# A change to a kernel

A Trainium2 kernel in raw Bass. Each change is traced through the code before it is run; then its result is given, and at the end why.

## The inputs

From the reference program:

~~~python
D_MODEL = 1024
BATCH = 1
SEQ = 1024
DEPTH = 1
DEC_BATCH = 1
DEC_SEQ = 64
PAST_LEN = 512
CHUNK = 64
D_MIX = D_MODEL
D_CONV = D_MIX // 4
D_ATT = D_MIX // 2
D_SC = D_MIX - D_CONV - D_ATT
N_HEADS_B = 8
HEAD_DIM_B = D_ATT // N_HEADS_B
CONV_A_WIDTH = 31
CONV_C_WIDTH = 3
BAND_CHUNKS = 8
BAND_PAST = BAND_CHUNKS * CHUNK
REL_CLIP = 128
N_REL = 2 * REL_CLIP + 1
N_MEM = 256
N_HEADS_X = 4
HEAD_DIM_X = D_MODEL // N_HEADS_X
D_FF = 4 * D_MODEL
EPS = 1e-6
NEG = -1e30
IN_COLS = 2 * D_CONV + 3 * D_ATT + 3 * D_SC
SPLITS = (D_CONV, 2 * D_CONV, 2 * D_CONV + D_ATT, 2 * D_CONV + 2 * D_ATT, 2 * D_CONV + 3 * D_ATT,
          2 * D_CONV + 3 * D_ATT + D_SC, 2 * D_CONV + 3 * D_ATT + 2 * D_SC)
kernel_name = 'hybrid_streaming_encoder_step'
~~~

The reference program's inputs, by name, type and shape:

~~~text
x_prompt: float32 [1, 1024, 1024]
x_sample: float32 [1, 64, 1024]
cache_conv_a: float32 [1, 1, 30, 256]
cache_band_k: float32 [1, 1, 512, 8, 64]
cache_band_v: float32 [1, 1, 512, 8, 64]
cache_conv_c: float32 [1, 1, 2, 256]
cache_mem_k: float32 [1, 1, 256, 4, 256]
cache_mem_v: float32 [1, 1, 256, 4, 256]
mem_prompt: float32 [1, 256, 1024]
norm_mix: float32 [1, 1024]
w_in: float32 [1, 1024, 2816]
conv_a_w: float32 [1, 31, 256]
conv_a_b: float32 [1, 256]
ln_a_g: float32 [1, 256]
ln_a_b: float32 [1, 256]
q_norm: float32 [1, 64]
k_norm: float32 [1, 64]
rel_bias: float32 [1, 8, 257]
conv_c_w: float32 [1, 3, 256]
out_norm: float32 [1, 1024]
w_out: float32 [1, 1024, 1024]
norm_x: float32 [1, 1024]
norm_mem: float32 [1, 1024]
w_xq: float32 [1, 1024, 1024]
w_xk: float32 [1, 1024, 1024]
w_xv: float32 [1, 1024, 1024]
xq_norm: float32 [1, 256]
xk_norm: float32 [1, 256]
w_xo: float32 [1, 1024, 1024]
norm_ff: float32 [1, 1024]
w_up: float32 [1, 1024, 4096]
w_down: float32 [1, 4096, 1024]
~~~

## The kernel

This version passes the check below. Parts that the changes do not touch are left out, as marked.

~~~python
from contextlib import ExitStack
import numpy as np
import concourse.bass as bass
from concourse import mybir
F32 = mybir.dt.float32
F32R = mybir.dt.float32r
ACT = mybir.ActivationFunctionType
ALU = mybir.AluOpType
AX = mybir.AxisListType
P = 128
D = 1024
KT = D // P
SEQ, DEC = 1024, 64
NCH = 3
CH = 364
T = NCH * CH
TOK = SEQ + DEC
# ... lines 18 to 23 left out
BC = [(0, 384, (0, 1, 2)), (384, 768, (3, 4, 5)), (768, T, (6, 7, 8))]
# ... lines 25 to 35 left out
HC = 272
HT = 544
N_PAIR = 15
N_PROD = 7 * N_PAIR
IN_ORDER = [0, 2, 1, 3, 18, 20, 16, 19, 21, 17] + list(range(4, 16))
TAPS = {4: 4, 5: 3, 6: 3, 7: 5, 8: 3, 9: 3, 10: 6, 11: 5, 12: 4, 13: 5, 14: 6, 15: 5, 16: 5, 17: 5}
class Semaphores:
    def __init__(self, sem):
# ... lines 44 to 148 left out
        self.x_pv = sem("x_pv")
        self.x_ohi = sem("x_ohi")
        self.x_olo = sem("x_olo")
        self.o_pad = sem("o_pad")
        self.y1_in = sem("y1_in")
        self.y2_out = sem("y2_out")
        self.y2_in = sem("y2_in")
        self.w_inx0 = sem("w_inx0")
        self.w_inx1 = sem("w_inx1")
        self.t_x = sem("t_x")
        self.t_f = sem("t_f")
        self.t_hi = sem("t_hi")
        self.t_lo = sem("t_lo")
        self.sp_sum = sem("sp_sum")
        self.sp_hi = sem("sp_hi")
        self.sp_lo = sem("sp_lo")
        self.prod = sem("prod")
        self.p_copy = sem("p_copy")
        self.u_add = sem("u_add")
        self.u_rel = sem("u_rel")
        self.u_sq = sem("u_sq")
        self.h_sq = sem("h_sq")
        self.h_out0 = sem("h_out0")
# ... lines 172 to 177 stand in the diff
        self.d_lo = sem("d_lo")
# ... lines 179 to 184 stand in the diff
class CrossOperands:
    def __init__(self, Q, KV):
        self.Q, self.KV = Q, KV
def build(nc, xT, memT, slabs, params, rbrev, ctxa, ctxc, kcT, vc, mkcT, mvc,
          o_y, o_ca, o_cc, o_k, o_v, o_kc, o_vc, o_mk, o_mv):
    ctx = ExitStack()
    with ctx:
        base = (nc.sbuf_base + 31) // 32 * 32
        TB = 4 * T
        A0, B0, Y0, W0 = base, base + 16 * TB, base + 32 * TB, base + 40 * TB
        R0 = W0 + 3 * 8192
        def at(name, shape, dt, off):
            return nc.alloc_sbuf_tensor_at(name, shape, dt, offset=off, align_bytes=16)
        def sem(name):
            return ctx.enter_context(nc.semaphore(name))
        A = [at("A_hi", [P, KT * T], F32R, A0), at("A_lo", [P, KT * T], F32R, A0 + 8 * TB)]
        B = [at("B_hi", [P, KT * T], F32R, B0), at("B_lo", [P, KT * T], F32R, B0 + 8 * TB)]
        Y = at("Y", [P, KT * T], F32, Y0)
        RAW = at("w_raw", [P, 2, D], F32, W0)
        WH = at("w_hi", [P, 2, D], F32R, W0 + 8192)
        WL = at("w_lo", [P, 2, D], F32R, W0 + 16384)
        TT = at("square", [P, T], F32, R0)
        RSTD = at("rstd", [P, T], F32, R0 + TB)
# ... lines 208 to 257 left out
        PT = [[at(f"pt_{n}{r}", [P, 4, 256], F32R, W0 + 4096 * (2 * r + x)) for x, n in enumerate(("hi", "lo"))]
# ... lines 259 to 274 left out
        for h, (q0, kv0) in enumerate(((B0 + 2 * TB, B0 + 10 * TB), (A0 + 8 * TB, A0 + 12 * TB), (A0, A0 + 4 * TB))):
# ... lines 276 to 279 left out
        CX, XR = CX + CX[1:2], XR + XR[1:2]
        XPT = [at("xpt_hi", [P, 2, 512], F32R, W0 + 8192), at("xpt_lo", [P, 2, 512], F32R, W0 + 8192 + 4096)]
        XS = at("x_scores", [P, 2, 2, NMEM], F32, W0 + 16384)
        HID = TT
        TH = [at(f"t{i}_hi", [P, 4, HT], F32R, B0 + 2 * i * TB) for i in range(4)]
        TL = [at(f"t{i}_lo", [P, 4, HT], F32R, B0 + (8 + 2 * i) * TB) for i in range(4)]
        TF = [at(f"t{i}_raw", [P, 4, HT], F32, B0 + (8 + 2 * i) * TB) for i in range(4)]
        TX = {i: at(f"x1{i}_scaled", [P, 4, HT], F32, B0 + 2 * i * TB) for i in (1, 3)}
        WQ = [at("wq_hi", [P, 4, 512], F32R, W0 + 8192), at("wq_lo", [P, 4, 512], F32R, W0 + 16384)]
        RAWX = at("w_raw_x", [P, 2, D], F32, Y0)
        SW = at("w_sum", [P, 4, 512], F32, Y0 + 8192)
        TMP = at("prod_tmp", [P, 3, HT], F32, Y0 + 16384)
        HST = at("hid_stage", [P, 2, SEQ + DEC], F32, Y0 + 22912)
        HD = [B, A]
        HR = [at("hid_raw_b", [P, KT * T], F32, B0 + 8 * TB), at("hid_raw_a", [P, KT * T], F32, A0 + 8 * TB)]
        hid_d = nc.dram_tensor("hid_d", [32, P, TOK], F32, kind="Internal").ap()
        y2_d = nc.dram_tensor("y2_d", [KT, P, T], F32, kind="Internal").ap()
        def y(i):
            return Y[:, i * T:(i + 1) * T]
        Y4, Y5 = y(4), y(5)
        PS = ctx.enter_context(nc.psum_tensor("ps", [P, 8, 512], F32))
        s = Semaphores(sem)
        w_in = [s.w_in0, s.w_in1]
# ... lines 303 to 309 stand in the diff
            return PAR[:, _cols[name] + i:_cols[name] + i + 1]
        def ps_tile(par):
            return PS[:, 3 * par:3 * par + 3, 0:CH]
        def chunks(ap):
            return ap.rearrange("p (c n) -> p c n", n=CH)
        def act_split(e, sl, par, tile_needed):
            e.wait_ge(w_in[par], sl * 8 + (16 - 8 * par - 8 * S_IN // 2))
            e.wait_ge(s.tile_done, tile_needed)
            e.activation(WH[:, par], RAW[:, par], ACT.Copy).then_inc(s.w_hi, 1)
        def dve_split(e, sl, par):
            e.wait_ge(s.w_hi, sl + 1)
            e.tensor_tensor(WL[:, par], RAW[:, par], WH[:, par].bitcast(F32), ALU.subtract).then_inc(s.w_lo, 1)
        def act_split_mem(e, i, q):
            e.wait_ge((w_in if q < 2 else w_in_mem)[q % 2], i * 16 + 16)
            e.wait_ge(s.tile_done, i * 4 + (q - 1))
            e.activation(WH[:, q % 2], (RAW if q < 2 else RAWM)[:, q % 2], ACT.Copy).then_inc(s.w_hi, 1)
        def dve_split_mem(e, i, q):
            e.wait_ge(s.w_hi, i * 4 + (q + 1))
            e.tensor_tensor(WL[:, q % 2], (RAW if q < 2 else RAWM)[:, q % 2], WH[:, q % 2].bitcast(F32), ALU.subtract)\
                .then_inc(s.w_lo, 1)
        def act_split2(e, sl, par):
            e.wait_ge(w_in[par], 8 * (sl - par) + 16 - 8 * S_IN // 2)
            e.activation(W2[0][:, par], RAW2[:, par], ACT.Copy).then_inc(s.w_hi, 1)
# ... lines 333 to 335 left out
        def cache_lo(e, j):
            r = AT[j % 2]
            for n, (dst, src) in enumerate(((r.KC, RKC[:, :]), (r.VC, RVC[:, :, :]))):
# ... lines 339 to 356 left out
        def pe_part(e, par, wpar, X, ks, W=None, k0=0, woff=0, first=True, last=True, kwait=None):
            wh, wl = W or (WH, WL)
            for n, k in enumerate(ks):
# ... lines 360 to 362 left out
                for m, (wt, xt) in enumerate(((wh, X[0]), (wh, X[1]), (wl, X[0]))):
                    for c in range(NCH):
                        col = (k0 + k) * T + c * CH
                        ins = e.matmul(PS[:, 3 * par + c, 0:CH], wt[:, wpar, w], xt[:, col:col + CH],
# ... lines 367 to 369 left out
        def pe_tile(e, par, wpar, X, nk=KT, **more):
            pe_part(e, par, wpar, X, range(nk), **more)
# ... lines 372 to 379 left out
        def pe_stat(e, cnt, pairs, rhs, bc_seen):
# ... lines 381 to 384 left out
            for b, t0 in enumerate(BLK):
                for n, src in enumerate(pairs):
# ... lines 387 to 390 left out
        def pe_bcast(e, cnt, src, first_wait=None, chunks=(0, 1, 2)):
# ... lines 392 to 395 left out
            for c in chunks:
                lo, hi, blocks = BC[c]
# ... lines 398 to 405 left out
                for b in blocks:
                    ins = e.transpose(PS[:, bank, BLK[b] - lo:BLK[b] - lo + P], src(b), ID[:, :])
                ins.then_inc(s.bc_done, 1)
                cnt.bc += 1
        def act_bcast(e, cnt, dst):
            for c, (lo, hi, blocks) in enumerate(BC):
                bank = 6 if c == 1 else 7
                e.wait_ge(s.bc_done, cnt.bc + 1)
                e.activation(dst[:, lo:hi], PS[:, bank, 0:hi - lo], ACT.Copy).then_inc(s.bc_used, 1)
# ... lines 415 to 451 left out
        N_XU, N_XQ = 20, 12
        def xblocks(u):
            return 1 if u % 5 == 4 else 2
        def xexps(u):
            return 9 * (u // 5) + 2 * (u % 5)
        def xgroup(u):
            return 3 * (u // 5) + (u % 5) // 2, u % 5 in (1, 3, 4)
        X_SPLIT = {0: ((1, 0), (1, 1)), 1: ((1, 2),), 2: ((1, 3),), 3: ((2, 0),), 4: ((2, 1),), 5: ((2, 2),), 6: ((2, 3),),
                   10: ((3, 0), (3, 1)), 11: ((3, 2),), 12: ((3, 3),)}
        def pair_raw(p):
            return RAW if p % 2 == 0 else RAWX
        def pair_wait(e, p, half):
            if p % 2 == 0:
                e.wait_ge(w_in[half], 448 + 16 * (p // 2 + 1))
            else:
                e.wait_ge(w_inx[half], 16 * (p // 2 + 1))
        def left(p, i):
            raw = pair_raw(p)
            plain = {0: raw[:, 0, 0:512], 3: raw[:, 0, 512:1024], 6: raw[:, 1, 512:1024]}
            return plain[i] if i in plain else SW[:, {1: 0, 2: 1, 4: 2, 5: 3}[i]]
        def bank(p, i):
            return {1: 2, 5: 2, 3: 4}.get(i, 6 if p % 2 == 0 else 0)
        def ps_pair(b):
# ... lines 475 to 483 stand in the diff
            return HST[:, m, n * HT:(n + 1) * HT]
        K_AC, K_O = (6, 7, 0, 1), (2, 3, 4, 5)
        block = ctx.enter_context(nc.Block())
        N_STAT_X = 17
        @block.sync
        def _(sp):
            sp.dma_start(PAR[:, :], params).then_inc(s.params_in, 16)
            for par in range(2):
                sp.dma_start(MR[:, 4 * par:4 * par + 4], memT[4 * par:4 * par + 4].rearrange("k p n -> p k n"))\
                    .then_inc(mem_in[par], 16)
                sp.dma_start(RAW[:, par], slabs[par]).then_inc(w_in[par], 16)
            for par in range(2):
                sp.dma_start(RAWM[:, par], slabs[2 + par]).then_inc(w_in_mem[par], 16)
            with sp.Fori(1, S_IN // 4) as i:
                for q in range(4):
                    sp.wait_ge(s.w_lo, i * 4 + q - 3)
                    sp.dma_start((RAW if q < 2 else RAWM)[:, q % 2],
                                 slabs[bass.ds(i * 4 + q, 1)].rearrange("o p c -> p (o c)"))\
                        .then_inc((w_in if q < 2 else w_in_mem)[q % 2], 16)
            for par in range(2):
                sp.wait_ge(s.w_lo, S_IN + par - 3)
                sp.dma_start(RAW[:, par], slabs[S_IN + par]).then_inc(w_in[par], 16)
            def load(i, buf):
                for par in range(2):
                    sp.wait_ge(s.w_lo, i * 2 + par - 1)
                    sp.dma_start(buf[:, par], slabs[bass.ds(i * 2 + par, 1)].rearrange("o p c -> p (o c)"))\
                        .then_inc(w_in[par], 16)
            with sp.Fori(S_IN // 2 + 1, S_OUT // 2) as i:
                load(i, RAW)
            sp.wait_ge(s.pv_done, 27)
            load(S_OUT // 2, RAW2)
            sp.wait_ge(s.pv_done, N_U)
            load(S_OUT // 2 + 1, RAW)
            def load_kv(h):
                for n, src in enumerate((o_mk[2 * h:2 * h + 2].rearrange("k p n -> p k n"),
# ... lines 519 to 521 left out
                    sp.dma_start(XR[h][:, n].rearrange("p (k n) -> p k n", k=2), src).then_inc(xkv_in[h % 2], 16)
            with sp.Fori(S_OUT // 2 + 2, S_XQ // 2 + 1) as i:
                load(i, RAW)
            sp.wait_ge(s.mem_stored, 32)
            sp.wait_ge(s.tile_done, S_XQ)
            load_kv(0)
            with sp.Fori(S_XQ // 2 + 1, S_XO // 2) as i:
                load(i, RAW)
            sp.wait_ge(s.tile_done, S_XO)
            load_kv(1)
            sp.wait_ge(s.xkv_hi, 2)
            load_kv(2)
            sp.wait_ge(s.xkv_hi, 4)
            sp.wait_ge(s.x_pv, 6)
            load_kv(3)
            sp.wait_ge(s.x_pv, 9)
            load(S_XO // 2, RAW2)
            with sp.Fori(S_XO // 2 + 1, S_UP // 2 + 1) as i:
                load(i, RAW)
            for p in range(N_PAIR):
                if p == 0:
                    sp.wait_ge(s.w_lo, S_UP + 2)
                elif p == 1:
                    sp.wait_ge(s.t_lo, 16)
                    sp.wait_ge(s.y2_out, 16 * KT)
                else:
                    sp.wait_ge(s.sp_lo, 7 * (p - 1))
                for half in range(2):
                    sp.dma_start(pair_raw(p)[:, half], slabs[S_UP + 2 + 2 * p + half])\
                        .then_inc((w_in if p % 2 == 0 else w_inx)[half], 16)
            for d in range(32):
                if d < 2:
                    sp.wait_ge(s.sp_lo, N_PROD)
                else:
# ... lines 556 to 561 stand in the diff
                if k:
                    g.wait_ge(s.x_in, 16 * k)
                g.dma_start(y(k), xT[k]).then_inc(s.x_in, 16)
                if k == 0:
                    g.memset(ID[:, :], 0.0).then_inc(s.zero_ready, 1)
                    g.wait_ge(s.zero_ready, 1)
                    g.affine_select(out=ID[:, :], in_=ID[:, :], compare_op=ALU.not_equal, fill=1.0, base=0,
                                    pattern=[[-1, P]], channel_multiplier=1).then_inc(s.const_ready, 1)
                    g.memset(SEL[:, :], 0.0).then_inc(s.zero_ready, 1)
                    g.wait_ge(s.zero_ready, 2)
                    for n, (ap, value) in enumerate((
                            (ONE[:, :], 1.0), (SEL[0:64, 0:1], 1.0),
                            (SEL[64:128, 1:2], 1.0), (EPSC[:, :], EPS), (ACC[:, :], 0.0))):
                        g.wait_ge(s.const_ready, n + 1)
                        g.memset(ap, value).then_inc(s.const_ready, 1)
            g.wait_ge(s.mk_norm, 8)
            g.dma_start(o_mk.rearrange("k p n -> p k n"), KV[:, 0:8]).then_inc(s.mem_stored, 16)
            g.wait_ge(s.mv_cp, 4)
            g.dma_start(o_mv.rearrange("a p n -> p a n"), VMN[:, :, :]).then_inc(s.mem_stored, 16)
            g.wait_ge(s.stat_done, 3)
            g.dma_start(UE[:, :, CA + SEQ:2 * CA + SEQ], ctxa.rearrange("i p n -> p i n")).then_inc(s.ctx_in, 16)
            for i in range(2):
                g.wait_ge(s.sq_done, 8)
                g.wait_ge(s.a_lo, 8)
# ... lines 586 to 590 left out
            g.tensor_scalar(BX[:, :], BX[:, :], -1.0, 0.0, ALU.mult, ALU.add).then_inc(s.bx_done, 1)
# ... lines 592 to 630 left out
            for j in range(4):
                g.dma_start(o_v[j], QKV[8 + j][:, 512:TOK]).then_inc(s.kv_out, 16)
            g.wait_ge(s.rep_out, 16)
            for j in range(4):
# ... lines 635 to 643 left out
                g.dma_start(o_k[j], QKV[4 + j][:, 512:TOK]).then_inc(s.kv_out, 16)
# ... lines 645 to 654 left out
                    g.wait_ge(s.y1_out, 16 * k)
                g.dma_start(y1_d[k], y(k)).then_inc(s.y1_out, 16)
            g.wait_ge(s.xkv_lo, 2)
            g.wait_ge(s.xq_lo, 2)
            for u in sorted(X_SPLIT):
                for h, part in X_SPLIT[u]:
                    x_lo_part(g, h, part)
            g.wait_ge(s.xq_lo, 8)
            g.wait_ge(s.y1_out, 128)
            for k in range(KT):
                if k:
                    g.wait_ge(s.y1_in, 16 * k)
                g.dma_start(y(k), y1_d[k]).then_inc(s.y1_in, 16)
            for m in range(KT):
                g.wait_ge(s.tile_read, S_XO + m + 1)
                if m:
                    g.wait_ge(s.y2_out, 16 * m)
                g.dma_start(y2_d[m], y(m)).then_inc(s.y2_out, 16)
            for j in range(2):
                g.wait_ge(s.h_sq, j + 1)
                g.dma_start(hid_d[j], HID[:, 0:TOK]).then_inc(h_out[j], 16)
            def hid_store(p, half):
                g.wait_ge(s.u_sq, 4 * p + 3 + half)
# ... lines 678 to 685 stand in the diff
                elif q == 1:
# ... lines 687 to 717 stand in the diff
        def _(e):
            cnt = Count()
            e.wait_ge(s.params_in, 16)
            for half in range(2):
                e.wait_ge(mem_in[half], 16)
                for k in range(4 * half, 4 * half + 4):
                    e.activation(MX[0][:, k * NMEM:(k + 1) * NMEM], MR[:, k], ACT.Copy,
                                 scale=par_col("norm_mem", k)).then_inc(s.mem_hi, 1)
                e.wait_ge(w_in[half], 16)
                e.activation(WH[:, half], RAW[:, half], ACT.Copy).then_inc(s.w_hi, 1)
            e.activation(MSQ[:, :, :], MR[:, :, :], ACT.Square).then_inc(s.mem_sq, 1)
            def x_hi(k):
                e.wait_ge(s.x_in, k * 16 + 16)
                e.wait_ge(s.params_in, 16)
                e.activation(A[0][:, bass.ds(k * T, T)], Y[:, bass.ds(k * T, T)], ACT.Copy,
                             scale=PAR[:, bass.ds(k + _cols["norm_mix"], 1)]).then_inc(s.a_hi, 1)
            act_split_mem(e, 0, 2)
            e.wait_ge(s.stat_done, 1)
            e.wait_ge(s.const_ready, 6)
            e.activation(CKR[:, 0:2], PS[:, 6, 0:4:2], ACT.Sqrt, bias=EPSC[:, :], scale=1.0 / D)\
                .then_inc(s.stat_read, 1)
            cnt.stat += 1
            e.wait_ge(s.bc_done, 1)
# ... lines 741 to 1011 left out
            def xo_hi(q):
                h, g = divmod(q, 3)
                e.wait_ge(s.x_pv, q + 1)
                for d in range(2):
                    lo, c, w = (512 * g, 0, 512) if g < 2 else (SEQ, 64, 64)
                    col = (2 * h + d) * T + lo
# ... lines 1018 to 1051 left out
            def t_hi(k):
                for n, i in enumerate((0, 2, 1, 3)):
# ... lines 1054 to 1058 left out
            def prod_copy(q):
# ... lines 1060 to 1062 left out
                e.wait_ge(s.prod, q + 1)
                if p:
                    e.wait_ge(s.u_add, 3 * (p - 1) + (1, 2, 3)[i])
                e.activation(halves(TMP[:, i]), ps_pair(bank(p, i)), ACT.Copy).then_inc(s.p_copy, 1)
            def left_hi(q):
                p, i = divmod(q, 7)
                if q < 2:
                    e.wait_ge(s.tile_done, S_UP + 1)
                elif q < 4:
                    e.wait_ge(s.tile_done, S_UP + 2)
                else:
                    e.wait_ge(s.prod, q - 3)
                if i in (0, 3):
                    pair_wait(e, p, 0)
                elif i == 6:
                    pair_wait(e, p, 1)
                else:
                    e.wait_ge(s.sp_sum, 4 * p + {1: 1, 2: 2, 4: 3, 5: 4}[i])
                e.activation(WQ[0][:, q % 4], left(p, i), ACT.Copy).then_inc(s.sp_hi, 1)
            def hid_square(q):
                p, i = divmod(q, 7)
                if i < 3:
                    return
                e.wait_ge(s.u_rel, 4 * p + i - 2)
# ... lines 1087 to 1093 stand in the diff
                par = (d + 1) % 2
                e.wait_ge(w_in[par], 448 + 128 + 16 * (d // 2 + 1))
                if d < 2:
                    e.wait_ge(s.prod, N_PROD - 1 + d)
                else:
                    e.wait_ge(s.d_done, d - 1)
                e.activation(WH[:, par], RAW[:, par], ACT.Copy).then_inc(s.d_hi, 1)
            quad_scaled(0)
            quad_scaled(1)
            t_hi(0)
            quad_scaled(2)
            act_root(e, cnt, D)
            t_hi(1)
            quad_scaled(3)
            act_bcast(e, cnt, RSTD)
            t_hi(2)
            hidden_std(0)
            t_hi(3)
            left_hi(0)
            hidden_std(1)
            for q in range(1, N_PROD):
                if q >= 4:
                    prod_copy(q - 4)
                left_hi(q)
                if q >= 5:
                    hid_square(q - 5)
            for q in range(N_PROD - 5, N_PROD):
# ... lines 1121 to 1134 stand in the diff
                if KT + d < 32:
                    hid_hi(KT + d)
        @block.vector
        def _(e):
            cnt = Count()
            e.wait_ge(s.params_in, 16)
            for half in range(2):
                for k in range(4 * half, 4 * half + 4):
                    e.wait_ge(s.mem_hi, k + 1)
                    sl = slice(k * NMEM, (k + 1) * NMEM)
                    e.scalar_tensor_tensor(MX[1][:, sl], MR[:, k], par_col("norm_mem", k), MX[0][:, sl].bitcast(F32),
                                           ALU.mult, ALU.subtract).then_inc(s.mem_lo, 1)
                dve_split(e, half, half)
            e.wait_ge(s.mem_sq, 1)
            e.tensor_reduce(MSUM[:, :], MSQ[:, :, :].rearrange("p k n -> p n k"), AX.X, ALU.add).then_inc(s.mem_sum, 1)
            def x_lo(k):
                e.wait_ge(s.a_hi, k + 1)
                e.scalar_tensor_tensor(A[1][:, bass.ds(k * T, T)], Y[:, bass.ds(k * T, T)],
                                       PAR[:, bass.ds(k + _cols["norm_mix"], 1)],
                                       A[0][:, bass.ds(k * T, T)].bitcast(F32), ALU.mult, ALU.subtract)\
                    .then_inc(s.a_lo, 1)
            def add_sq(n):
                e.wait_ge(s.sq_done, n + 1)
                e.tensor_tensor(ACC[:, :], ACC[:, :], TT[:, :], ALU.add).then_inc(s.acc_done, 1)
# ... lines 1159 to 1189 left out
            def evac(i, dst):
                e.wait_ge(s.tile_done, S_IN + i + 1)
                e.wait_ge(s.bc_used, 4)
                e.tensor_tensor(chunks(dst), ps_tile(i % 2), chunks(RSTD[:, :]), ALU.mult).then_inc(s.tile_read, 1)
# ... lines 1194 to 1198 left out
            for i in (6, 7):
                e.memset(y(i)[:, TOK:T], 0.0).then_inc(s.pad_ready, 1)
# ... lines 1201 to 1216 left out
            def glu(i):
# ... lines 1218 to 1222 left out
                e.tensor_tensor(UE[:, i, 2 * CA + SEQ:UEW], y(2)[:, SEQ:TOK], y(3)[:, SEQ:TOK], ALU.mult)\
# ... lines 1224 to 1232 left out
            def conv_taps(n):
                for _ in range(n):
# ... lines 1235 to 1240 left out
                    if j == 0:
                        e.tensor_scalar(CAV[:, h], UE[:, h, j:j + CAW], w, par_col("conv_a_b", h), ALU.mult, ALU.add)\
                            .then_inc(s.conv_step, 1)
                    elif j < CA:
                        e.wait_ge(s.conv_step, tap[0] - 1)
                        e.scalar_tensor_tensor(CAV[:, h], UE[:, h, j:j + CAW], w, CAV[:, h], ALU.mult, ALU.add)\
                            .then_inc(s.conv_step, 1)
                    else:
# ... lines 1249 to 1252 left out
                        for lo, n_, src in ((0, SEQ, 0), (SEQ, DEC, SEQ + CA)):
                            e.scalar_tensor_tensor(y(h)[:, lo:lo + n_], UE[:, h, j + src:j + src + n_], w,
                                                   CAV[:, h, src:src + n_], ALU.mult, ALU.add)\
                                .then_inc(s.conv_step, 1)
                    tap[0] += 1
            def conv_c(i, out):
                for j in range(3):
# ... lines 1260 to 1266 left out
                    else:
                        e.wait_ge(s.c3_done, 3 * i + j)
                        e.scalar_tensor_tensor(out[:, 0:T - CC], src, w, out[:, 0:T - CC], ALU.mult, ALU.add)\
                            .then_inc(s.c3_done, 1)
            def group_sum(n):
                e.wait_ge(s.g_sq, 2 * n + 2)
                e.tensor_tensor(TT[:, :], TT[:, :], Y4, ALU.add).then_inc(s.g_sum, 1)
            for i in range(4, 22):
# ... lines 1275 to 1286 left out
                elif i in (5, 8):
# ... lines 1288 to 1292 left out
                    e.tensor_tensor(y(c)[:, 2 * CC + SEQ:T], a[:, SEQ:TOK], b[:, SEQ:TOK], ALU.mult)\
                        .then_inc(s.uc_done, 1)
                    conv_c(c, a)
                elif i in (6, 9):
# ... lines 1297 to 1303 left out
                    e.tensor_tensor(y(6 + c)[:, SEQ:TOK], b[:, SEQ:TOK], a[:, SEQ + CC:T - CC], ALU.mult)\
# ... lines 1305 to 1330 left out
                if i == 20:
# ... lines 1332 to 1338 left out
                    for h in range(2):
                        e.wait_ge(s.ya_sig, h + 1)
                        e.scalar_tensor_tensor(y(h), y(h), par_col("ln_a_b", h), SGM[h][:, :], ALU.add, ALU.mult)\
# ... lines 1342 to 1345 left out
            def heads_nrm(dst, gain, done, c):
                lo, hi, _ = BC[c]
                e.wait_ge(s.bc_done, cnt.bc + 1)
                e.scalar_tensor_tensor(dst[:, lo:hi], dst[:, lo:hi], gain, PS[:, 6 if c == 1 else 7, 0:hi - lo],
# ... lines 1350 to 1372 left out
            def biased(n):
# ... lines 1374 to 1379 left out
                for h in range(2):
                    m = 2 * (n % 2) + h
                    e.tensor_tensor_reduce(
                        out=SS[n % 2][:, h, 0:cols], in0=PS[:, 2 * h:2 * h + 2].rearrange("p a b -> p (a b)")[:, 0:cols],
                        in1=BIAS[j % 2][:, h, off:off + cols], scale=1.0, scalar=3e38, op0=ALU.add, op1=ALU.min,
# ... lines 1385 to 1404 left out
            for i in range(2, 6):
                e.memset(y(i)[:, TOK:T], 0.0).then_inc(s.pad_ready, 1)
            e.wait_ge(s.gq_ready, 2)
            def o_add(i):
                e.wait_ge(s.o_sq, i + 1)
                e.wait_ge(s.o_sum, i - 1)
                e.tensor_tensor(OS[0][:, :], OS[0][:, :], OS[1][:, :], ALU.add).then_inc(s.o_sum, 1)
# ... lines 1412 to 1418 left out
            def ya_norm(chunks):
                for c in chunks:
                    lo, hi, _ = BC[c]
                    e.wait_ge(s.bc_done, cnt.bc + 1)
                    for h in range(2):
                        ins = e.scalar_tensor_tensor(y(h)[:, lo:hi], y(h)[:, lo:hi], par_col("out_norm", h),
                                                     PS[:, 6 if c == 1 else 7, 0:hi - lo], ALU.mult, ALU.mult)
# ... lines 1426 to 1473 left out
            def residual(t0, i, par, norm, src_in, acc0):
# ... lines 1475 to 1477 left out
                ym = Y[:, bass.ds(m * T, T)]
                e.tensor_tensor(chunks(ym), ps_tile(par), chunks(ym), ALU.add).then_inc(s.tile_read, 1)
                e.wait_ge(s.a_hi, m + (acc0 + 1))
                e.wait_ge(s.tile_read, m + (t0 + 1))
                e.scalar_tensor_tensor(A[1][:, bass.ds(m * T, T)], ym, PAR[:, bass.ds(m + _cols[norm], 1)],
# ... lines 1483 to 1486 left out
                e.tensor_tensor(ACC[:, :], ACC[:, :], TT[:, :], ALU.add).then_inc(s.acc_done, 1)
# ... lines 1488 to 1494 left out
            def xevac(i):
# ... lines 1496 to 1499 left out
                e.tensor_tensor(chunks(y(i)), ps_tile(i % 2), chunks(RSTD[:, :]), ALU.mult).then_inc(s.tile_read, 1)
            def xq_nrm(h, chunks):
                e.wait_ge(s.xs_sq, 2 * h + 2)
                for c in chunks:
                    lo, hi, _ = BC[c]
# ... lines 1505 to 1507 left out
                    for k in range(2):
                        ins = e.scalar_tensor_tensor(y(2 * h + k)[:, lo:hi], y(2 * h + k)[:, lo:hi],
                                                     GQ[:, 1 + k:2 + k], PS[:, 6 if c == 1 else 7, 0:hi - lo],
# ... lines 1511 to 1513 left out
            def xmin(u):
# ... lines 1515 to 1519 left out
                e.tensor_reduce(MIN[:, m:m + nb], PS[:, u % 2, 0:nb * NMEM].rearrange("p (b k) -> p b k", k=NMEM),
                                AX.X, ALU.min).then_inc(s.x_min, 1)
# ... lines 1522 to 1535 left out
            for i in range(8):
# ... lines 1537 to 1540 left out
                if i % 2:
# ... lines 1542 to 1548 left out
                    e.tensor_tensor(XSQ[0][:, :], XSQ[0][:, :], XSQ[1][:, :], ALU.add).then_inc(s.xs_sum, 1)
# ... lines 1550 to 1562 left out
            def xo_lo(q):
                h, g = divmod(q, 3)
                for d in range(2):
                    lo, c, w = (512 * g, 0, 512) if g < 2 else (SEQ, 64, 64)
                    col = (2 * h + d) * T + lo
# ... lines 1568 to 1572 left out
            for u in range(N_XU):
# ... lines 1574 to 1586 left out
                if u == 8:
                    for X in B:
# ... lines 1589 to 1591 left out
                        e.memset(X[:, :].bitcast(F32).rearrange("p (k t) -> p k t", t=T)[:, :, TOK:T], 0.0)\
# ... lines 1593 to 1607 left out
            def relu_std(j):
# ... lines 1609 to 1611 left out
                e.scalar_tensor_tensor(chunks(HID[:, :]), ps_tile(j % 2), 0.0, chunks(RSTD[:, :]),
                                       ALU.max, ALU.mult).then_inc(s.tile_read, 1)
            def t_raw(k):
                lo, hi = slice(0, HT), slice(HT, 2 * HT)
                g1, g2 = par_col("norm_ff", k), par_col("norm_ff", k + 4)
                e.wait_ge(s.t_x, 2 * k + 1)
                e.scalar_tensor_tensor(TF[0][:, k], y(k)[:, hi], g1, TX[1][:, k], ALU.mult, ALU.subtract)\
                    .then_inc(s.t_f, 1)
                e.wait_ge(s.t_x, 2 * k + 2)
                e.scalar_tensor_tensor(TF[2][:, k], y(k + 4)[:, hi], g2, TX[3][:, k], ALU.mult, ALU.subtract)\
                    .then_inc(s.t_f, 1)
                e.wait_ge(s.t_f, 4 * k + 1)
                e.scalar_tensor_tensor(TF[1][:, k], y(k + 4)[:, hi], g2, TF[0][:, k], ALU.mult, ALU.subtract)\
                    .then_inc(s.t_f, 1)
                e.wait_ge(s.t_f, 4 * k + 3)
                e.scalar_tensor_tensor(TF[3][:, k], y(k + 4)[:, lo], g2, TF[1][:, k], ALU.mult, ALU.subtract)\
                    .then_inc(s.t_f, 1)
            def t_lo(k):
                for n, i in enumerate((0, 2, 1, 3)):
# ... lines 1631 to 1633 left out
            def left_sum(q):
# ... lines 1635 to 1637 left out
                if i == 1:
# ... lines 1639 to 1642 left out
                    e.tensor_tensor(SW[:, 0], a21, a22, ALU.add).then_inc(s.sp_sum, 1)
# ... lines 1644 to 1656 left out
            def combine(q):
# ... lines 1658 to 1664 left out
                if i < 6:
                    t = {3: 0, 4: 1, 5: 2}[i]
                    e.wait_ge(s.p_copy, 3 * p + t + 1)
                    e.tensor_tensor(halves(hid_half(i)), ps_pair(bank(p, i)), halves(TMP[:, t]), ALU.add)\
                        .then_inc(s.u_add, 1)
                else:
                    e.scalar_tensor_tensor(halves(hid_half(i)), ps_pair(bank(p, i)), 0.0, halves(RSTD[:, 0:HT]),
# ... lines 1672 to 1680 left out
            def hid_lo(t):
                q, k = divmod(t, KT)
                sl = slice(k * T, k * T + TOK)
                e.wait_ge(s.h_hi, t + 1)
                e.tensor_tensor(HD[q % 2][1][:, sl], HR[q % 2][:, sl], HD[q % 2][0][:, sl].bitcast(F32), ALU.subtract)\
                    .then_inc(s.h_lo, 1)
            def down_lo(d):
                par = (d + 1) % 2
                e.wait_ge(s.d_hi, d + 1)
                e.tensor_tensor(WL[:, par], RAW[:, par], WH[:, par].bitcast(F32), ALU.subtract).then_inc(s.d_lo, 1)
            t_raw(0)
            t_raw(1)
            t_lo(0)
            t_raw(2)
            dve_recip(e, cnt)
            cnt.bc += 3
            t_lo(1)
            t_raw(3)
            e.wait_ge(s.bc_used, cnt.used(cnt.bc))
            relu_std(0)
            t_lo(2)
            t_lo(3)
            left_sum(1)
            left_lo(0)
            relu_std(1)
            for q in range(1, N_PROD):
                if q >= 4:
                    combine(q - 4)
                if q + 1 < N_PROD:
                    left_sum(q + 1)
                left_lo(q)
# ... lines 1712 to 1740 stand in the diff
            e.wait_ge(s.const_ready, 6)
            def mem_tile(par, first=False):
                for k in range(KT):
                    if first:
                        e.wait_ge(s.mem_lo, k + 1)
                    for m, (wt, xt) in enumerate(((WH, MX[0]), (WH, MX[1]), (WL, MX[0]))):
                        ins = e.matmul(PS[:, 3 * par, 0:NMEM], wt[:, par, k * P:(k + 1) * P],
                                       xt[:, k * NMEM:(k + 1) * NMEM],
                                       start=(k == 0 and m == 0), stop=(k == KT - 1 and m == 2))
                ins.then_inc(s.tile_done, 1)
            e.wait_ge(s.w_lo, 1)
            mem_tile(0, first=True)
            e.wait_ge(s.mem_sum, 1)
            for b in range(2):
                ins = e.matmul(PS[:, 6, 2 * b:2 * b + 2], MSUM[:, b * P:(b + 1) * P], ONE[:, :], start=True, stop=True)
            ins.then_inc(s.stat_done, 1)
            cnt.stat += 1
            e.wait_ge(s.ck_rc, 1)
            for b in range(2):
                ins = e.transpose(PS[:, 7, b * P:(b + 1) * P], CKC[:, b:b + 1].to_broadcast([P, P]), ID[:, :])
            ins.then_inc(s.bc_done, 1)
            cnt.bc += 1
            e.wait_ge(s.w_lo, 2)
            mem_tile(1)
# ... lines 1765 to 1859 left out
            def scores(n):
# ... lines 1861 to 1869 left out
                q0 = P * b if b < 8 else TOK - P
# ... lines 1871 to 1875 left out
                for K, k0, w, bank in parts:
                    for m, (qx, kx) in enumerate(((0, 0), (1, 0), (0, 1))):
# ... lines 1878 to 1896 left out
            def values(n):
# ... lines 1898 to 1904 left out
                for kt in range(tiles):
# ... lines 1906 to 1908 left out
                    for m, (vx, px) in enumerate(((0, 0), (0, 1), (1, 0))):
# ... lines 1910 to 1937 left out
            for n in range(N_U):
# ... lines 1939 to 1953 left out
                if n in (27, 28):
# ... lines 1955 to 1957 left out
                    pe_bcast(e, cnt, crc, rc_wait(n_rc), chunks=(0, 1) if n == 27 else (2,))
# ... lines 1959 to 1994 left out
            for h in range(3):
                xq_tile(2 * h + 2)
                if h:
                    pe_bcast(e, cnt, crc, chunks=(2,))
# ... lines 1999 to 2001 left out
                pe_bcast(e, cnt, crc, rc_wait(n_rc), chunks=(0, 1))
            def xscores(u):
# ... lines 2004 to 2013 left out
                for b in range(xblocks(u)):
                    q0 = P * (2 * p + b) if p < 4 else TOK - P
                    steps = [(k, qx, kx) for k in range(2) for qx, kx in ((0, 0), (1, 0), (0, 1))]
                    for n, (k, qx, kx) in enumerate(steps):
# ... lines 2018 to 2031 left out
            def xvalues(q):
# ... lines 2033 to 2042 left out
                for d in range(2):
                    steps = [(k, vx, px) for k in range(2) for vx, px in ((0, 0), (0, 1), (1, 0))]
                    for n, (k, vx, px) in enumerate(steps):
# ... lines 2046 to 2053 left out
            pe_bcast(e, cnt, crc, chunks=(2,))
# ... lines 2055 to 2096 left out
            def right(i, x, k, c):
                if i in (0, 3, 5):
                    k0, n0 = {0: (0, 0), 3: (4, 0), 5: (4, 1)}[i]
                    col = (k0 + k) * T + n0 * HT + c * HC
                    return A[x][:, col:col + HC]
                t = {1: 0, 2: 1, 4: 2, 6: 3}[i]
                return (TH, TL)[x][t][:, k, c * HC:(c + 1) * HC]
            def product(q):
# ... lines 2105 to 2126 left out
                elif i == 5:
                    e.wait_ge(s.p_copy, 3 * p + 2)
                else:
                    e.wait_ge(s.u_add, 3 * p + 2)
                b = bank(p, i)
                for k in range(4):
                    if p == 0 and i in (1, 2, 4, 6):
                        e.wait_ge(s.t_lo, 4 * k + {1: 1, 4: 2, 2: 3, 6: 4}[i])
                    for m, (wx, xx) in enumerate(((0, 0), (0, 1), (1, 0))):
                        for c in range(2):
                            ins = e.matmul(PS[:, b + c, 0:HC], WQ[wx][:, q % 4, k * P:(k + 1) * P], right(i, xx, k, c),
                                           start=(i in (0, 1, 3) and k == 0 and m == 0),
                                           stop=(k == 3 and m == 2), skip_group_check=(i in (2, 4, 5, 6)))
                ins.then_inc(s.prod, 1)
            for q in range(N_PROD):
                product(q)
            def down(d):
                q, m = divmod(d, KT)
                par = (d + 1) % 2
                X = HD[q % 2]
                e.wait_ge(s.d_lo, d + 1)
                if d == 0:
                    e.wait_ge(s.u_add, 3 * N_PAIR)
                elif d == 1:
# ... lines 2151 to 2165 stand in the diff
_OUTS = {"o_y": (KT, P, T), "o_ca": (2, 2, P, CA), "o_cc": (2, 2, P, CC), "o_k": (4, P, 576), "o_v": (4, P, 576),
         "o_kc": (4, P, 448), "o_vc": (448, 512), "o_mk": (KT, P, NMEM), "o_mv": (2, P, D)}
def layout(inp):
    f = lambda n: np.asarray(inp[n])
    xT = np.zeros((D, T), np.float32)
    xT[:, :SEQ] = f("x_prompt")[0].T
    xT[:, SEQ:TOK] = f("x_sample")[0].T
    def k1024(w):
        return w.reshape(KT, P, -1, P).transpose(2, 1, 0, 3).reshape(-1, P, D)
    down = f("w_down")[0]
    slabs = np.concatenate([k1024(f("w_xk")[0]), k1024(f("w_xv")[0]), k1024(f("w_in")[0])[IN_ORDER],
                            k1024(f("w_out")[0]), k1024(f("w_xq")[0]), k1024(f("w_xo")[0]), k1024(f("w_up")[0])]
                           + [k1024(down[q * D:(q + 1) * D]) for q in range(4)])
    def cols(v):
        return v.reshape(-1, P).T
    par = np.concatenate([
        cols(f("norm_mix")[0]), cols(f("norm_x")[0]), cols(f("norm_ff")[0]), cols(f("norm_mem")[0]),
        cols(f("out_norm")[0]), cols(f("ln_a_g")[0]), cols(f("ln_a_b")[0]), cols(f("conv_a_b")[0]),
        cols(f("conv_a_w")[0]), cols(f("conv_c_w")[0]), cols(np.tile(f("q_norm")[0], 2)),
        cols(np.tile(f("k_norm")[0], 2)), cols(f("xq_norm")[0]), cols(f("xk_norm")[0])], axis=1)
    a = {
        "xT": xT.reshape(KT, P, T), "memT": f("mem_prompt")[0].T.reshape(KT, P, NMEM), "slabs": slabs, "params": par,
        "rbrev": f("rel_bias")[0][:, ::-1],
        "ctxa": f("cache_conv_a")[0, 0].T.reshape(2, P, CA), "ctxc": f("cache_conv_c")[0, 0].T.reshape(2, P, CC),
# ... lines 2190 to 2194 left out
def returned(o):
    yT = o["o_y"].reshape(D, T)
# ... lines 2197 to 2202 left out
    return tuple(c(x) for x in (
        yT[:, :SEQ].T[None], yT[:, SEQ:TOK].T[None], ca[0][None, None], band(kn[:512]), band(vn[:512]), cc[0][None, None],
# ... lines 2205 to 2216 left out
~~~

## The check

Each version is built for the chip and then run in the instruction-level simulator with its race detector on. The run must end, and the outputs must be finite and agree with the reference within bounds. A version can fail by a data race, a semaphore race, a deadlock, NaN or inf, wrong values, a read of memory that it has not written, or a refusal by the build. The simulator fills memory that was never written with NaN and refuses most reads of bytes that still belong to an earlier tile.

## Change 1, to the kernel above

~~~diff
--- before.py
+++ after.py
@@ -172,6 +172,8 @@
         self.h_out1 = sem("h_out1")
         self.h_in0 = sem("h_in0")
         self.h_in1 = sem("h_in1")
+        self.h_in2 = sem("h_in2")
+        self.h_in3 = sem("h_in3")
         self.h_hi = sem("h_hi")
         self.h_lo = sem("h_lo")
         self.d_hi = sem("d_hi")
@@ -179,6 +181,11 @@
         self.d_done = sem("d_done")
         self.d_read = sem("d_read")
         self.stored = sem("stored")
+        self.d_piece = sem("d_piece")
+        self.d_piece_read = sem("d_piece_read")
+        self.piece_out0 = sem("piece_out0")
+        self.piece_out1 = sem("piece_out1")
+        self.piece_out2 = sem("piece_out2")
 class BandOperands:
     def __init__(self, Q, K, V, KC, VC):
         self.Q, self.K, self.V, self.KC, self.VC = Q, K, V, KC, VC
@@ -303,7 +310,9 @@
         w_in_mem = [s.w_in_mem0, s.w_in_mem1]
         w_inx = [s.w_inx0, s.w_inx1]
         h_out = [s.h_out0, s.h_out1]
-        h_in = [s.h_in0, s.h_in1]
+        h_in = [s.h_in0, s.h_in1, s.h_in2, s.h_in3]
+        piece_out = [s.piece_out0, s.piece_out1, s.piece_out2]
+        PIECES = ((0, CH), (CH, 2 * CH), (2 * CH, TOK))
         mem_in = [s.mem_in0, s.mem_in1]
         xkv_in = [s.xkv_in0, s.xkv_in1]
         def par_col(name, i=0):
@@ -475,9 +484,6 @@
             return PS[:, b:b + 2, 0:HC]
         def halves(ap):
             return ap.rearrange("p (c n) -> p c n", n=HC)
-        def ps_down(d):
-            b = 4 * (d % 2)
-            return PS[:, b:b + 4, 0:HC]
         QUAD = {3: (0, 0), 4: (1, 1), 5: (0, 1), 6: (1, 0)}
         def hid_half(i):
             m, n = QUAD[i]
@@ -556,6 +562,11 @@
                     sp.wait_ge(s.d_lo, d - 1)
                 par = (d + 1) % 2
                 sp.dma_start(RAW[:, par], slabs[S_DN + d]).then_inc(w_in[par], 16)
+            for c, (lo, hi) in enumerate(PIECES):
+                sp.wait_ge(s.d_piece_read, c + 1)
+                sp.dma_start(o_y[KT - 1][:, lo:hi], y(KT - 1)[:, lo:hi]).then_inc(piece_out[c], 16)
+            for c in range(NCH):
+                sp.wait_ge(piece_out[c], 16)
         @block.gpsimd
         def _(g):
             for k in range(KT):
@@ -678,8 +689,8 @@
                 g.dma_start(hid_d[2 * p + 2 + half], HST[:, half]).then_inc(h_out[half], 16)
             def hid_load(t):
                 q, k = divmod(t, KT)
-                if t >= 2:
-                    g.wait_ge(h_in[t % 2], 16 * (t // 2))
+                if t >= 4:
+                    g.wait_ge(h_in[t % 4], 16 * (t // 4))
                 g.wait_ge(h_out[t % 2], 16 * (t // 2 + 1))
                 if q == 0:
                     g.wait_ge(s.prod, 7 * (N_PAIR - 1) + (2, 3, 5, 7)[k // 2])
@@ -687,31 +698,34 @@
                     g.wait_ge(s.prod, N_PROD)
                 else:
                     g.wait_ge(s.d_done, 8 * (q - 1))
-                g.dma_start(HR[q % 2][:, k * T:k * T + TOK], hid_d[t]).then_inc(h_in[t % 2], 16)
+                g.dma_start(HR[q % 2][:, k * T:k * T + TOK], hid_d[t]).then_inc(h_in[t % 4], 16)
             for p in range(N_PAIR - 1):
                 hid_store(p, 0)
                 hid_store(p, 1)
-            for t in range(4):
+            for t in range(6):
                 hid_load(t)
             hid_store(N_PAIR - 1, 0)
-            hid_load(4)
-            hid_load(5)
             hid_load(6)
             hid_load(7)
             hid_store(N_PAIR - 1, 1)
-            for m in range(KT):
+            def y2_load(m):
                 if m == 0:
                     g.wait_ge(s.h_out0, 16 * 16)
                     g.wait_ge(s.h_out1, 16 * 16)
                 else:
                     g.wait_ge(s.y2_in, 16 * m)
                 g.dma_start(y(m), y2_d[m]).then_inc(s.y2_in, 16)
-            for t in range(KT, 32):
+            y2_load(0)
+            y2_load(1)
+            for m in range(2, KT):
+                y2_load(m)
+                hid_load(KT + m - 2)
+            for t in range(2 * KT - 2, 32):
                 hid_load(t)
-            for m in range(KT):
+            for m in range(KT - 1):
                 g.wait_ge(s.d_read, 24 + m + 1)
                 g.dma_start(o_y[m], y(m)).then_inc(s.stored, 16)
-            g.wait_ge(s.stored, 128)
+            g.wait_ge(s.stored, 16 * (KT - 1))
             for q, v in ((s.state_out, 96), (s.mem_stored, 32), (s.cache_out, 32), (s.kv_out, 128)):
                 g.wait_ge(q, v)
         @block.scalar
@@ -1087,7 +1101,7 @@
                 e.activation(hid_half(i), hid_half(i), ACT.Square).then_inc(s.u_sq, 1)
             def hid_hi(t):
                 q, k = divmod(t, KT)
-                e.wait_ge(h_in[t % 2], 16 * (t // 2 + 1))
+                e.wait_ge(h_in[t % 4], 16 * (t // 4 + 1))
                 e.activation(HD[q % 2][0][:, k * T:k * T + TOK], HR[q % 2][:, k * T:k * T + TOK], ACT.Copy)\
                     .then_inc(s.h_hi, 1)
             def down_hi(d):
@@ -1121,14 +1135,20 @@
                 if q > N_PROD - 5:
                     prod_copy(q)
                 hid_square(q)
-                if q == N_PROD - 4:
+                i = q % 7
+                if i == 3:
                     hid_hi(0)
                     hid_hi(1)
-                if q == N_PROD - 2:
+                if i == 4:
                     down_hi(0)
+                    hid_hi(2)
+                if i == 5:
+                    hid_hi(3)
+                    hid_hi(4)
+            hid_hi(5)
             down_hi(1)
-            for t in range(2, KT):
-                hid_hi(t)
+            hid_hi(6)
+            hid_hi(7)
             for d in range(32):
                 if d + 2 < 32:
                     down_hi(d + 2)
@@ -1712,29 +1732,38 @@
                 if q >= 4:
                     relu(q - 4)
             for q in range(N_PROD - 4, N_PROD):
+                i = q % 7
+                if i == 5:
+                    hid_lo(0)
+                    hid_lo(1)
+                    down_lo(0)
+                if i == 6:
+                    hid_lo(2)
+                    hid_lo(3)
                 combine(q)
                 relu(q)
-                if q == N_PROD - 4:
-                    hid_lo(0)
-                    hid_lo(1)
-                if q == N_PROD - 2:
-                    down_lo(0)
+            hid_lo(4)
+            hid_lo(5)
             down_lo(1)
-            for t in range(2, KT):
-                hid_lo(t)
-            for d in range(32):
+            hid_lo(6)
+            hid_lo(7)
+            for d in range(31):
                 m = d % KT
                 e.wait_ge(s.d_done, d + 1)
                 if d < KT:
                     e.wait_ge(s.y2_in, 16 * (m + 1))
                 else:
                     e.wait_ge(s.d_read, d - KT + 1)
-                ym = halves(y(m)[:, 0:TOK])
-                e.tensor_tensor(ym, ps_down(d), ym, ALU.add).then_inc(s.d_read, 1)
+                e.tensor_tensor(chunks(y(m)), ps_tile(d % 2), chunks(y(m)), ALU.add).then_inc(s.d_read, 1)
                 if d + 2 < 32:
                     down_lo(d + 2)
                 if KT + d < 32:
                     hid_lo(KT + d)
+            e.wait_ge(s.d_read, 24)
+            for c, (lo, hi) in enumerate(PIECES):
+                e.wait_ge(s.d_piece, c + 1)
+                e.tensor_tensor(y(KT - 1)[:, lo:hi], PS[:, 3 + c, 0:hi - lo], y(KT - 1)[:, lo:hi], ALU.add)\
+                    .then_inc(s.d_piece_read, 1)
         @block.tensor
         def _(e):
             cnt = Count()
@@ -2151,15 +2180,24 @@
                     e.wait_ge(s.u_rel, 4 * N_PAIR)
                 else:
                     e.wait_ge(s.d_read, d - 1)
-                for k in range(KT):
-                    if m == 0:
-                        e.wait_ge(s.h_lo, 8 * q + k + 1)
-                    for n, (wt, xt) in enumerate(((WH, X[0]), (WH, X[1]), (WL, X[0]))):
-                        for c in range(4):
-                            ins = e.matmul(PS[:, 4 * (d % 2) + c, 0:HC], wt[:, par, k * P:(k + 1) * P],
-                                           xt[:, k * T + c * HC:k * T + (c + 1) * HC],
-                                           start=(k == 0 and n == 0), stop=(k == KT - 1 and n == 2))
-                ins.then_inc(s.d_done, 1)
+                if d < 31:
+                    for k in range(KT):
+                        if m == 0:
+                            e.wait_ge(s.h_lo, 8 * q + k + 1)
+                        for n, (wt, xt) in enumerate(((WH, X[0]), (WH, X[1]), (WL, X[0]))):
+                            for c in range(NCH):
+                                ins = e.matmul(PS[:, 3 * (d % 2) + c, 0:CH], wt[:, par, k * P:(k + 1) * P],
+                                               xt[:, k * T + c * CH:k * T + (c + 1) * CH],
+                                               start=(k == 0 and n == 0), stop=(k == KT - 1 and n == 2))
+                    ins.then_inc(s.d_done, 1)
+                else:
+                    for c in range(NCH):
+                        for k in range(KT):
+                            for n, (wt, xt) in enumerate(((WH, X[0]), (WH, X[1]), (WL, X[0]))):
+                                ins = e.matmul(PS[:, 3 + c, 0:CH], wt[:, par, k * P:(k + 1) * P],
+                                               xt[:, k * T + c * CH:k * T + (c + 1) * CH],
+                                               start=(k == 0 and n == 0), stop=(k == KT - 1 and n == 2))
+                        ins.then_inc(s.d_piece, 1)
             for d in range(32):
                 down(d)
 _INS = ["xT", "memT", "slabs", "params", "rbrev", "ctxa", "ctxc", "kcT", "vc", "mkcT", "mvc"]
~~~

### Trace

1. Hunks in order.
- Semaphores: adds `h_in2`, `h_in3`, `d_piece`, `d_piece_read`, `piece_out0..2`.
- `h_in` has four entries; `PIECES` = (0,364), (364,728), (728,1088).
- `ps_down` is removed.
- Sync: three piece stores of `o_y[7]` from `y(7)`.
- GpSimd: `hid_load` indexes `t % 4`; loads 0 to 5 precede `hid_store(14, 0)`; `y2_load` interleaves with loads 8 to 13; `o_y` stores cover m = 0..6.
- Scalar: `hid_hi` waits on `h_in[t % 4]`; tail reordered.
- Vector: tail reordered; the down add covers `chunks(y(m))` and `ps_tile(d % 2)`; three piece adds from banks 3 to 5.
- Tensor: `down` uses 3 chunks of 364 in banks `3 * (d % 2) + c` in place of 4 chunks of 272; d = 31 runs chunk by chunk.

2. Widths. T = 3 × 364 = 1092, TOK = 1088. The old matmul read 4 × 272 = 1088 columns per k. The new one reads `xt[:, k * T + c * CH:k * T + (c + 1) * CH]`; c = 2 covers 728..1091. So columns 1088..1091 of every k block of `B_hi`, `B_lo` (q even) and `A_hi`, `A_lo` (q odd) are new reads. 364 fp32 fit one bank. `hid_hi` writes `k * T:k * T + TOK`, `hid_lo` writes `slice(k * T, k * T + TOK)`, and the load fills `HR` to TOK. None writes the four pad columns.

3. Who wrote the B pads? Vector at `u == 8` runs `memset(X[:, :].bitcast(F32)...[:, :, TOK:T], 0.0)` for both B tensors, under the B names. Afterwards TH, TL, TF and TX alias B. Each `[P, 4, HT]` tensor holds 2176 elements from element offset 2i × 1092, since 2 × TB bytes are 2184 elements. TH[0] covers B_hi elements 0..2175. The pad of k = 0 is 1088..1091, inside TH[0]. The pad of k = 1 is 2180..2183, outside it. So even-k pads hold finite TH or TL data last written under another name, and odd-k pads keep the zeros. `down(0)` at k = 0, c = 2 reads 1088..1091 through `B_hi`. Does the simulator refuse this as bytes of another tile? These tensors come from `alloc_sbuf_tensor_at`, and the Trainium skill does not say how fixed-offset aliases are tracked. The bytes are written and finite, and were once written as `B_hi`.

4. Ordering of those pad reads. TH is written by `t_hi`, TL by `t_lo`; the tensor engine has waited `s.t_lo` up to 16 in `product`, before any `down`. No later writer touches the pads, so no unordered write exists. For A: `x_hi` and `x_lo` write T columns per block, as does the A[1] line of `residual`; cross operands alias A in between, and `residual` rewrites it in full width. `hidden_std` tiles use `pe_part` with 364-wide chunks over A, so those pads are already written under the A names; their final writers lie in lines left out.

5. Pad results. A matmul's moving column n feeds output column n only, so pad data lands in PSUM columns 360..363 of bank 2 or 5. The add puts it in `y(m)[:, 1088:1092]`; `y2_load` fills all T columns of `y(m)`. Stores of `o_y[0..6]` carry finite junk in the pad. `o_y[7][:, 1088:1092]` is now never written. `returned` slices `yT[:, :SEQ]` and `yT[:, SEQ:TOK]`, so the pad stays out of the returned values.

6. Banks at d = 0 and 1. Bank table for p = 14: i = 1, 5 use banks 2,3; i = 3 uses 4,5; i = 0, 2, 4, 6 use 6,7. `down(0)` now writes banks 0,1,2 and waits `u_add >= 45`: three adds per pair, i = 3, 4, 5, so the last read of banks 2,3 by `combine` is done, and that combine waited for `p_copy` 45, covering the scalar copies. Banks 0,1 belong to p = 13, earlier on the vector queue with `u_add` counted. `down(1)` writes 3,4,5; the printed wait `u_rel >= 60` sits in the d == 1 branch. Banks 6,7 are no longer touched. For d ≥ 2, `d_read >= d - 1` frees the bank set of d − 2: d = 31 needs 30, the add of d = 29 on banks 3..5. Piece c is read from bank 3 + c after `d_piece >= c + 1` while the tensor engine writes bank 4 + c, a different bank.

7. `h_in` counts. t = 0..3 raise each semaphore to 16. t = 4 waits `h_in[0] >= 16` and raises it to 32; `hid_hi(4)` waits 32. t = 31 waits `h_in[3] >= 112`; `hid_hi(31)` waits 128. One DMA per semaphore is in flight. Can `hid_hi(0)`'s wait for 16 be met by load 4? Load 4 issues only after 16 is reached, so 16 always means load 0 landed. `y2_in` keeps its chain `16 * m`; vector waits `16 * (m + 1)`.

8. Cycles in the tail. Loads 4, 5 wait `prod >= 103`, loads 6, 7 `prod >= 105`. All `left_hi` and `left_lo` precede the tails. Main loop at q = 104 has done `combine(100)`, `relu(100)`; `product(103)` waits `p_copy >= 44` and `product(104)` waits `u_add >= 44`.
Scalar tail: q = 100 `hid_square`; q = 101 (i = 3) `prod_copy`, square, `hid_hi(0,1)`; q = 102 `down_hi(0)` needs `prod >= 104`; q = 103 `hid_hi(3,4)`; q = 104 square.
`p_copy` counts three per pair, so 44 is the second copy of p = 14. The mapping of `prod_copy(q)` to t is in lines left out; its position against `hid_square` is unchanged, and the old order already had `down_hi(0)` only at q = 103. Now it sits after `hid_square(102)`, needing product 103. With `combine(102)` waiting `p_copy >= 44` and `hid_square(102)` waiting on `relu(102)`, copy 44 precedes that point, so product 103 can run.
Vector: `combine(101)`, `combine(102)` give `u_add` 44 before `hid_lo(0)`. `hid_lo(0,1)` need `h_hi` 2, `down_lo(0)` needs `d_hi` 1; both precede `hid_square(103)`. `hid_lo(2,3)` at i = 6 need `hid_hi(3)`, after `hid_square(103)`, which needs `relu(103)`, already issued. `hid_square(104)` follows `hid_hi(4)`, whose load needs only `prod >= 103`. `hid_store(14, 0)` needs `u_sq >= 59` and holds loads 6, 7; these are used after `hid_square(104)`. No cycle forms.

9. `down_hi(0)` writes `WH[:, 1]`, bytes 4096..8191 of WQ[0], slots 2,3. Products 102, 103 use slots 2, 3; `prod >= 104` covers both, and product 104 uses slot 0. `down_lo(0)` follows via `d_hi`. RAW reuse waits `sp_lo >= 105`, unchanged.

10. Loads 8..13 wait `prod >= 105` before overwriting A_lo. `y2_load(0)` waits both `h_out` at 256, which frees HST; y(2..7) loads chain behind it. Loads 14, 15 follow; load 16 waits `d_done >= 8`, which needs the adds for m ≤ 5, whose y2 loads are all issued earlier. The `h_out` waits `16 * (t // 2 + 1)` are unchanged.

11. Final tile. `d_done` ends at 31; scalar `down_hi(31)` waits 30, vector d = 30 waits 31. `d_read` ends at 31, the last GpSimd wait being 24 + 6 + 1 = 31. `d_read >= 24` orders the d = 23 add on `y(7)` before the pieces. Each piece store has its own semaphore, and `stored` ends at 112.

12. Weighing. No cycle, bank conflict or ambiguous wait is found. The riskiest new access is the matmul read of pad columns 1088..1091 of B and A, possibly refused as aliased bytes. The `u == 8` memset and the TH/TL writes, ordered by the `s.t_lo` waits, leave those of B written and finite. The forecast is a pass, with a refused pad read as the main alternative.

Verdict before the run: it passes the check (chance of passing: 66 in 100).

### Result

The version read memory that it had not written, or went out of bounds.

~~~text
RuntimeError: Attempt to read data for sbuf tensor B_hi_51 (id: 8) accessed memory that's potentially conflicting with
  - t0_hi_164 (line 204, 
~~~

## Trying a fix

Step 3 found the read and step 12 named its refusal. In the message, `B_hi_51` is the matmul operand and `t0_hi_164` the alias over columns 1088 to 1091. The list is cut after "(line 204,". Stopping chunk 2 at `TOK` avoids pads in both `B` and `A`.

~~~diff
--- before.py
+++ after.py
@@ -1755,5 +1755,8 @@
                 else:
                     e.wait_ge(s.d_read, d - KT + 1)
-                e.tensor_tensor(chunks(y(m)), ps_tile(d % 2), chunks(y(m)), ALU.add).then_inc(s.d_read, 1)
+                b = 3 * (d % 2)
+                ym, yt = chunks(y(m)[:, 0:2 * CH]), y(m)[:, 2 * CH:TOK]
+                e.tensor_tensor(ym, PS[:, b:b + 2, 0:CH], ym, ALU.add)
+                e.tensor_tensor(yt, PS[:, b + 2, 0:TOK - 2 * CH], yt, ALU.add).then_inc(s.d_read, 1)
                 if d + 2 < 32:
                     down_lo(d + 2)
@@ -2186,15 +2189,15 @@
                             e.wait_ge(s.h_lo, 8 * q + k + 1)
                         for n, (wt, xt) in enumerate(((WH, X[0]), (WH, X[1]), (WL, X[0]))):
-                            for c in range(NCH):
-                                ins = e.matmul(PS[:, 3 * (d % 2) + c, 0:CH], wt[:, par, k * P:(k + 1) * P],
-                                               xt[:, k * T + c * CH:k * T + (c + 1) * CH],
+                            for c, (lo, hi) in enumerate(PIECES):
+                                ins = e.matmul(PS[:, 3 * (d % 2) + c, 0:hi - lo], wt[:, par, k * P:(k + 1) * P],
+                                               xt[:, k * T + lo:k * T + hi],
                                                start=(k == 0 and n == 0), stop=(k == KT - 1 and n == 2))
                     ins.then_inc(s.d_done, 1)
                 else:
-                    for c in range(NCH):
+                    for c, (lo, hi) in enumerate(PIECES):
                         for k in range(KT):
                             for n, (wt, xt) in enumerate(((WH, X[0]), (WH, X[1]), (WL, X[0]))):
-                                ins = e.matmul(PS[:, 3 + c, 0:CH], wt[:, par, k * P:(k + 1) * P],
-                                               xt[:, k * T + c * CH:k * T + (c + 1) * CH],
+                                ins = e.matmul(PS[:, 3 + c, 0:hi - lo], wt[:, par, k * P:(k + 1) * P],
+                                               xt[:, k * T + lo:k * T + hi],
                                                start=(k == 0 and n == 0), stop=(k == KT - 1 and n == 2))
                         ins.then_inc(s.d_piece, 1)
~~~

The widths 364, 364 and 360 cover exactly the 1088 columns that `hid_hi` and `hid_lo` write, and the adds read no unwritten PSUM column. `d_read` still rises once per tile, now after two adds, which relies on Vector completing in order. The unstored pad of `o_y[7]` is sliced away by `returned`. A hidden fault in the reordered tails is the larger remaining risk, but the recounted waits favour a pass. Chance of passing: 79 in 100.

The patched version passed the check.

The run confirms that chunks ending at `TOK` cure the refused read; the patched version was not run on a chip. All three chunks and the early `y(7)` pieces stay, at the cost of a second Vector add per tile for d below 31. No run tested that split alone. The forecast's "once per tile" overlooks d = 31, which raises `d_piece_read`. The last piece store could also cover the pad of `o_y[7]`.

## Why change 1 failed

The check decides: it refuses most reads of bytes that still belong to an earlier tile, a matmul operand's as here included. For k = 0 the pad was last written by `t_hi`, after the `u == 8` memset. The body of `t_hi` is left out, but the message names `t0_hi_164`, whose printed placement covers that pad. Before the change, 4 × 272 = 1088 columns kept the same alias out of reach. By the code, only the checker objects: pad data reaches only output pad columns, which the printed slices in `returned` drop.

The trace in hindsight. Step 3 located the fault and released it. It computed that the k = 0 pad lies inside `TH[0]`, asked "Does the simulator refuse this as bytes of another tile?", then closed with "The bytes are written and finite, and were once written as `B_hi`." That assumed an earlier write under the name keeps the read legal. Step 12 repeated the error: "written and finite" is not the test. Step 4 proved only ordering.

Step 4's claim that the A pads "are already written under the A names" leans on omitted lines. Step 8 correctly ended the main loop at `combine(100)` and placed `combine(101)` in the Vector tail; its no-cycle finding stands, as the patched version keeps that order and passed.

To carry over. When a change widens a read of a tensor placed at a fixed offset and aliased by others, find the last writer of each newly read byte; if it wrote under another tensor's name, the simulator refuses most such reads, a matmul operand's as here included, even when the data is finite and was once written under the reader's name.
